# A change to a kernel

A Trainium2 kernel in Tile for eight cores. Each change is traced through the code before it is run; then its result is given, and at the end why.

## The inputs

From the reference program:

~~~python
D_MODEL = 1024
BATCH = 1
SEQ = 256
DEPTH = 2
GRID_W = 64
CTX_LEN = 256
N_GROUPS = 4
GROUP_W = D_MODEL // 4
MIX_W = 4 * GROUP_W
SUB_W = GROUP_W // N_GROUPS
CHUNK = 128
POOL_WINDOWS = (2, 4, 8, 16)
MLA_HEADS = 4
QK_NOPE = 64
QK_ROPE = 32
V_HEAD = 64
QK_HEAD = QK_NOPE + QK_ROPE
Q_LORA = 3 * D_MODEL // 16
KV_LORA = D_MODEL // 8
ROPE_BASE = 10000.0
Q_BLOCK = 128
D_FF = 7 * D_MODEL // 2
N_EXPERTS = 8
TOP_K = 2
N_ADA = 6
EPS = 1e-6
N_DENSE = (DEPTH + 1) // 2
N_MOE = DEPTH // 2
OFF_A = 0
OFF_B = OFF_A + 2 * GROUP_W
OFF_CQ = OFF_B + GROUP_W
OFF_CKV = OFF_CQ + Q_LORA
OFF_CKR = OFF_CKV + KV_LORA
OFF_D = OFF_CKR + QK_ROPE
IN_W = OFF_D + GROUP_W
kernel_name = 'hybrid_parallel_groups_dit_block'
_drawn_inputs = setup_float32
def setup_float32(seed: int = 0) -> dict:
    key = jax.random.key(0)
    ks = iter(jax.random.split(key, 40))
    def nrm(shape, scale):
        return jax.random.normal(next(ks), shape, jnp.float32) * scale
    def gain(shape, noise=0.02):
        return 1.0 + nrm(shape, noise)
    D = D_MODEL
    return {
        'x': nrm((BATCH, SEQ, D), 1.0),
        'c': nrm((BATCH, D), 1.0),
        'ctx': nrm((BATCH, CTX_LEN, D), 1.0),
        'c_ctx': nrm((D,), 1.0),
        'ada_w': nrm((DEPTH, D, N_ADA * D), 0.5 * D ** -0.5),
        'ada_b': nrm((DEPTH, N_ADA * D), 0.02),
        'norm1_g': gain((DEPTH, D)),
        'w_in': nrm((DEPTH, D, IN_W), D ** -0.5),
        'gmlp_norm_g': gain((DEPTH, GROUP_W)),
        'spatial_w': nrm((DEPTH, N_GROUPS, CHUNK, CHUNK), CHUNK ** -0.5),
        'spatial_b': gain((DEPTH, N_GROUPS, CHUNK)),
        'pool_w': nrm((DEPTH, N_GROUPS, SUB_W, SUB_W), SUB_W ** -0.5),
        'pool_scale': gain((DEPTH, GROUP_W), 0.1),
        'q_norm_g': gain((DEPTH, Q_LORA)),
        'w_uq': nrm((DEPTH, Q_LORA, MLA_HEADS * QK_HEAD), Q_LORA ** -0.5),
        'kv_norm_g': gain((DEPTH, KV_LORA)),
        'w_ukv': nrm((DEPTH, KV_LORA, MLA_HEADS * (QK_NOPE + V_HEAD)), KV_LORA ** -0.5),
        'qk_q_g': gain((DEPTH, QK_HEAD)),
        'qk_k_g': gain((DEPTH, QK_HEAD)),
        'fourier_w': nrm((DEPTH, GROUP_W, GROUP_W), GROUP_W ** -0.5),
        'w_out': nrm((DEPTH, MIX_W, D), MIX_W ** -0.5),
        'norm2_g': gain((DEPTH, D)),
        'ffn_w_gate': nrm((N_DENSE, D, D_FF), D ** -0.5),
        'ffn_w_up': nrm((N_DENSE, D, D_FF), D ** -0.5),
        'ffn_w_down': nrm((N_DENSE, D_FF, D), D_FF ** -0.5),
        'router_w': nrm((N_MOE, D, N_EXPERTS), D ** -0.5),
        'moe_w_gate': nrm((N_MOE, N_EXPERTS, D, D_FF), D ** -0.5),
        'moe_w_up': nrm((N_MOE, N_EXPERTS, D, D_FF), D ** -0.5),
        'moe_w_down': nrm((N_MOE, N_EXPERTS, D_FF, D), D_FF ** -0.5),
    }
def setup_float32(seed=0):
    import zlib
    import numpy as np
    out = dict(_drawn_inputs(seed))
    spreads = {}
    factors = {'ctx': 5.045,
     'norm1_g': 4.306,
     'gmlp_norm_g': 8.0,
     'spatial_b': 8.0,
     'pool_scale': 2.672,
     'q_norm_g': 8.0,
     'kv_norm_g': 8.0,
     'qk_q_g': 8.0,
     'qk_k_g': 8.0,
     'norm2_g': 3.465}
    for name, (base, spread) in spreads.items():
        noise = np.random.default_rng([zlib.crc32(name.encode()), seed]).standard_normal(out[name].shape)
        drawn = base * np.exp(spread * noise) if base else spread * noise
        out[name] = jnp.asarray(drawn.astype(out[name].dtype))
    for name, factor in factors.items():
        out[name] = (out[name] * factor).astype(out[name].dtype)
    return out
def setup_inputs():
    return {k: jnp.asarray(v).astype(jnp.bfloat16) for k, v in setup_float32(0).items()}
~~~

## The kernel

This version passes the check below. Parts that the changes do not touch are left out, as marked.

~~~python
import numpy as np
import concourse.bass as bass
from concourse import mybir
from concourse.kernels.custom_comms.mesh import (
    tile_mesh_allgather_device,
    tile_mesh_alltoall_device,
    tile_mesh_reducescatter_device,
)
F32 = mybir.dt.float32
F16 = mybir.dt.float16
BF16 = mybir.dt.bfloat16
AF = mybir.ActivationFunctionType
ALU = mybir.AluOpType
AX = mybir.AxisListType
GROUPS = [list(range(8))]
EPS = 1e-6
D = 1024
KC = 8
# ... lines 19 to 42 left out
def host_tables():
    L = 256
# ... lines 45 to 48 left out
    for r in range(8):
        a, g = r // 4, r % 4
        w = (2, 4, 8, 16)[g]
        lo = np.clip(t - w // 2, 0, L)
        hi = np.clip(t - w // 2 + w, 0, L)
# ... lines 54 to 60 left out
    cc = np.stack([np.cos(angc) / 8.0, -np.sin(angc) / 8.0], 1)
# ... lines 62 to 65 left out
    S = np.concatenate([-np.sin(ra)[:, :, None], np.sin(ra)[:, :, None]], 2).reshape(L, 32)
# ... lines 67 to 92 left out
    pair = ((m_[:, None] // 64 == m_[None] // 64) & (m_[:, None] % 16 == m_[None] % 16)).astype(np.float16)
# ... lines 94 to 105 left out
    return dict(
        t1=t1.astype(np.float16), t2=t2.astype(np.float16),
        selp=selp, tri=tri.astype(np.float16), iota=iota.astype(np.float16),
        pair=pair,
        i16=np.eye(128, dtype=np.float16),
    )
def kernel(tc, ins, outs):
# ... lines 113 to 119 left out
    with contextlib.ExitStack() as es:
# ... lines 121 to 123 left out
        mx = mx_cm.__enter__()
# ... lines 125 to 127 left out
        def sm(shape, dt=F32, name="sm"):
            return ps.tile(shape, dt, tag="sm", name=name)
# ... lines 130 to 135 left out
        es.enter_context(tc.manual_schedule(engines={mybir.EngineType.SP, mybir.EngineType.Pool}))
# ... lines 137 to 140 left out
        i16 = cp.tile([128, 128], F16, name="i16")
# ... lines 142 to 149 left out
        for s, nm in enumerate(("x", "ctx")):
            src = ins[nm][0]
# ... lines 152 to 159 left out
        def load_wi(l):
            wi[l] = mx.tile([128, KC, NW], BF16, name=f"wi{l}", tag="wi")
            win = ins["w_in"][l].rearrange("(k p) n -> p k n", p=128)
            dma(out=wi[l][:, :, OCQ:OKR + 32], in_=win[:, :, OFF_CQ:OFF_D])
        def load_mixer(l):
            win = ins["w_in"][l].rearrange("(k p) n -> p k n", p=128)
            dma(out=wi[l][:, :, OV:OV + 256], in_=win[:, :, 256:512])
            dma(out=wi[l][:, :, OU:OU + 64], in_=win[:, :, bass.ds(grp * 64, 64)])
            uq[l] = mx.tile([128, 2, 128], BF16, name=f"uq{l}", tag="uq")
            dma(out=uq[l][:, 0, 0:96], in_=ins["w_uq"][l, 0:128, :])
            dma(out=uq[l][0:64, 1, 0:96], in_=ins["w_uq"][l, 128:192, :])
            ukv[l] = mx.tile([128, 128], BF16, name=f"ukv{l}", tag="ukv")
            dma(out=ukv[l][:], in_=ins["w_ukv"][l])
            dma(out=wi[l][:, :, OZ:OZ + 64], in_=win[:, :, bass.ds(grp * 64 + OFF_B, 64)])
            dma(out=wi[l][:, :, OZ + 64:OZ + 128], in_=win[:, :, bass.ds(grp * 64 + OFF_D, 64)])
# ... lines 175 to 207 left out
        def gate(ap):
            n = ngate[0]
            ngate[0] += 1
            dma(out=gsc[0:1, n * 4:n * 4 + 1] if ap.dtype == F16 else gsf[0:1, n:n + 1], in_=ap)
        mh = cp.tile([128, 16], F32, name="mh")
# ... lines 213 to 221 left out
        pt = sm([128, 16], F16, name="cT")
# ... lines 223 to 225 left out
        i16bf = cp.tile([128, 128], BF16, name="i16bf")
        nc.vector.tensor_copy(i16bf[:], i16[:])
        pt = sm([128, 44], BF16, name="nT")
# ... lines 229 to 246 left out
        def ada_send(l, sb2, during=None):
            adaR[l] = cp.tile([96, 128], F32, name=f"adaR{l}")
            with tc.collective(replica_groups=GROUPS, shared_outs=[adaR[l][:]], sems=1) as cc:
                cc.remote_dma_broadcast_einops(adaR[l][:], sb2[:], remote_sem=cc.sems[0], repeat="R p f -> S (R p) f")
                if during:
                    during()
                cc.wait_inc(cc.sems[0], 16, acquire=[adaR[l][:]])
        def ada_fin(l):
            adaH[l] = cp.tile([96, 128], F16, name=f"adaH{l}")
            nc.vector.tensor_copy(adaH[l][:], adaR[l][:])
            pt3 = sm([128, 96], name="ada_t3")
            nc.tensor.transpose(pt3[:], adaR[l][:], i32[0:96, 0:96])
            adaT[l] = cp.tile([128, 48, 2], F32, name=f"adaT{l}")
            nc.vector.tensor_copy(adaT[l][:].rearrange("p a b -> p (a b)"), pt3[:])
# ... lines 261 to 273 left out
        xo = []
        for s, nm in enumerate(("x", "ctx")):
            xo.append(mx.tile([128, 256], BF16, name=f"xo{s}"))
# ... lines 277 to 281 left out
        pair = mx.tile([128, 128], F32, name="pair")
# ... lines 283 to 306 left out
        pre = pre_cm.__enter__()
# ... lines 308 to 310 left out
        def mod_vectors(l):
            for w, (sh, sc) in enumerate(((0, 1), (3, 4))):
                for s in range(2):
                    A = cp.tile([128, KC], F32, name=f"A{l}{w}{s}")
                    nc.vector.scalar_tensor_tensor(out=A[:], in0=adaT[l][:, sc * 8:sc * 8 + 8, s], scalar=1.0, in1=ng[:, w, l, :], op0=ALU.add, op1=ALU.mult)
                    modA[l, w, s] = (A, adaT[l][:, sh * 8:sh * 8 + 8, s])
# ... lines 317 to 324 left out
        def gate_bcast(l, i):
            for s in range(2 if l == 0 else 1):
                gb[l, i, s] = mx.tile([128, D], F16, name=f"gb{l}{i}{s}", tag=f"gb{s}")
                bcast_rows(l, (2, 5)[i], s, 128, gb[l, i, s][:])
# ... lines 329 to 353 left out
        for k in range(KC):
# ... lines 355 to 357 left out
            for s in range(2):
                A, B = modA[0, 0, s]
# ... lines 360 to 384 left out
        def prep_tr(l):
            pt = sm([128, 128], BF16, name="wspT")
            nc.tensor.transpose(pt[:], wsp[l][:], i16bf[:])
            wspT = mx.tile([128, 128], BF16, name=f"wspT{l}")
            nc.vector.tensor_copy(wspT[:], pt[:])
            pt = sm([128, 2, 64], BF16, name="fwT")
            for c in range(2):
                nc.tensor.transpose(pt[:, c, :], fw[l][:, c * 128:(c + 1) * 128], i16bf[0:64, 0:64])
            fwT = mx.tile([128, 2, 64], BF16, name=f"fwT{l}")
            nc.vector.tensor_copy(fwT[:], pt[:])
            prep[l] = prep[l] + (wspT, fwT)
        def prep_out(l):
            wspT, fwT = prep[l][3:5]
            w1 = w1t[l]
            pt = bigp()
            for h in range(2):
                for c in range(2):
                    nc.tensor.matmul(pt[h][64:128, :], fwT[:, c, :], wod[l][:, c, h * 512:(h + 1) * 512], start=(c == 0), stop=(c == 1))
            nc.scalar.copy(w1[64:128, 0:512], pt[0][64:128, :])
            nc.scalar.copy(w1[64:128, 512:1024], pt[1][64:128, :])
            prep[l] = prep[l] + (w1,)
# ... lines 406 to 411 left out
        def mixer_body(l, hT, S, part):
# ... lines 413 to 415 left out
            T = S * 128
            V_, A_, G_, M_ = nc.vector, nc.scalar, nc.gpsimd, nc.tensor
# ... lines 418 to 438 left out
            pss = sm([128, 16], name="pss")
            for i in range(4):
                M_.matmul(pss[:, i:i + 1], sqkv[:, i * 128:(i + 1) * 128], oneb[:], start=True, stop=True)
            if l == 0:
                prep_tr(0)
            w8 = wk.tile([128, 2, 4], F32, name="w8")
            V_.tensor_scalar(out=w8[:], in0=pss[:, 0:4].unsqueeze(1).broadcast_to([128, 2, 4]), scalar1=1.0 / 128, scalar2=EPS, op0=ALU.mult, op1=ALU.add)
            r8 = wk.tile([128, 2, 4], F32, name="r8")
            G_.tensor_tensor(out=r8[:].rearrange("p a b -> p (a b)"), in0=w8[:].rearrange("p a b -> p (a b)"), in1=mhp[:], op=ALU.pow)
            sqk = wk.tile([96, 512], BF16, name="sqk")
            A_.activation(sqk[:], pX[0:96, :], AF.Square)
            kg = wk.tile([128, 512], F16, name="kg")
            V_.tensor_tensor(out=kg[:], in0=pX[:], in1=kCS[:], op=ALU.mult)
            pcq = sm([128, 2, T], name="pcq")
            kmm(v3(pcq[:, 0, :]), (OCQ, OCQ + 128), h_own)
            kmm(v3(pcq[0:64, 1, :]), (OCQ + 128, OCQ + 192), h_own)
            for i in range(4):
                M_.matmul(pss[:, 4 + 2 * i:6 + 2 * i], sqk[:, i * 128:(i + 1) * 128], sel2, start=True, stop=True)
            cqT = wk.tile([128, 2, 256], F16, name="cqT")
            A_.activation(cqT[:, 0, 0:T], pcq[:, 0, :], AF.Copy, scale=gc[:, 1:2])
            A_.activation(cqT[0:64, 1, 0:T], pcq[0:64, 1, :], AF.Copy, scale=gc[0:64, 2:3])
            sqc = wk.tile([128, 2, 256], BF16, name="sqc")
            A_.activation(sqc[:, 0, 0:T], pcq[:, 0, :], AF.Square)
            A_.activation(sqc[0:64, 1, 0:T], pcq[0:64, 1, :], AF.Square)
            ssk = pss[:, 4:12].rearrange("p (i j) -> p i j", j=2)
            y4 = wk.tile([128, 4], F32, name="y4")
            V_.scalar_tensor_tensor(out=y4[:], in0=ssk[:, :, 1], scalar=96 * EPS, in1=w8[:, 0, :], op0=ALU.add, op1=ALU.mult)
            V_.tensor_tensor(out=y4[:], in0=y4[:], in1=ssk[:, :, 0], op=ALU.add)
            a4 = wk.tile([128, 4], F32, name="a4")
            G_.tensor_tensor(out=a4[:], in0=y4[:], in1=mhp[:, 0:4], op=ALU.pow)
            pu = sm([64, T], name="pu_")
            kmm(v3(pu[:]), (OU, OU + 64), h_own)
            pq = sm([128, T], name="pq")
            M_.matmul(pq[:], uq[l][:, 0, :], cqT[:, 0, 0:T], start=True, stop=False)
            M_.matmul(pq[:], uq[l][0:64, 1, :], cqT[0:64, 1, 0:T], start=False, stop=True)
            sqq = wk.tile([96, 256], BF16, name="sqq")
            A_.activation(sqq[:, 0:T], pq[0:96, :], AF.Square)
            qg = wk.tile([128, 256], F16, name="qg")
            V_.tensor_tensor(out=qg[:, 0:T], in0=pq[:], in1=qCS[:, 0:T], op=ALU.mult)
            ab = wk.tile([128, 2, 4], F16, name="ab")
            V_.tensor_copy(ab[:, 0, :], a4[:])
            V_.tensor_tensor(out=ab[:, 1, :], in0=a4[:], in1=r8[:, 1, :], op=ALU.mult)
            pBC = sm([128, 4, 128], name="pBC")
            for i in range(4):
                M_.matmul(pBC[0:64, i, :], ab[:, 0, i:i + 1].broadcast_to([128, 64]), i16[:], start=True, stop=True)
                M_.matmul(pBC[64:128, i, :], ab[:, 1, i:i + 1].broadcast_to([128, 64]), i16[:], start=True, stop=True)
            pqa = sm([128, T], name="pqa")
            M_.matmul(pqa[:], dup, qg[:, 0:T], start=True, stop=True)
            qa = wk.tile([128, 256], F16, name="qa")
            A_.copy(qa[:, 0:T], pqa[:])
            kT = wk.tile([128, 512], F16, name="kT")
            V_.tensor_tensor(out=kT[:], in0=kg[:], in1=pBC[:].rearrange("p a b -> p (a b)"), op=ALU.mult)
            for s in own:
                M_.matmul(pss[:, 12 + s:13 + s], sqc[:, 0, s * 128:(s + 1) * 128], oneb[:], start=True, stop=False)
                M_.matmul(pss[:, 12 + s:13 + s], sqc[0:64, 1, s * 128:(s + 1) * 128], oneb[0:64], start=False, stop=True)
                M_.matmul(pss[:, 14 + s:15 + s], sqq[:, s * 128:(s + 1) * 128], oneb[0:96], start=True, stop=True)
            y6 = wk.tile([128, 2, 2], F32, name="y6")
            V_.tensor_scalar(out=y6[:, 1, 0:S], in0=pss[:, 12:12 + S], scalar1=EPS / 192, scalar2=EPS * EPS, op0=ALU.mult, op1=ALU.add)
            V_.scalar_tensor_tensor(out=y6[:, 0, 0:S], in0=pss[:, 14:14 + S], scalar=1.0 / 96, in1=y6[:, 1, 0:S], op0=ALU.mult, op1=ALU.add)
            rq = wk.tile([128, 2, 2], F32, name="rq")
            G_.tensor_tensor(out=rq[:, 0, 0:S], in0=y6[:, 0, 0:S], in1=mhp[:, 0:S], op=ALU.pow)
            uT = wk.tile([64, 256], F32, name="uT")
            A_.activation(uT[:, 0:T], pu[:], AF.Gelu_apprx_tanh)
# ... lines 502 to 507 left out
            for s in own:
                pS = sm([128, 512], name="pS")
                nk, off = (512, 0) if s == 0 else (256, 256)
                M_.matmul(pS[:, 0:nk], qa[:, s * 128:(s + 1) * 128], kT[:, off:512], start=True, stop=True)
                V_.reduce_max(mxv[:, s:s + 1], pS[:, 0:nk], axis=AX.X)
                V_.tensor_scalar(out=nb_[:, s:s + 1], in0=mxv[:, s:s + 1], scalar1=rq[:, 0, s:s + 1], scalar2=-1.0, op0=ALU.mult, op1=ALU.mult)
                A_.activation(P[:, s * 512:s * 512 + nk], pS[:, 0:nk], AF.Exp, bias=nb_[:, s:s + 1], scale=rq[:, 0, s:s + 1], accum_out=ls[:, s:s + 1])
            uv = wk.tile([128, 2, 256], F32, name="uv")
            ssv = wk.tile([128, 2], F32, name="ssv")
            jk = wk.tile([128, 256], BF16, name="jk")
            pvs = []
            for s in own:
                pv = sm([128, 256], name="pv")
                for k in range(KC):
                    M_.matmul(pv[:], hT[:, k, bass.ds(half * 128 + s * 256, 128)], W[:, k, OV:OV + 256], start=(k == 0), stop=(k == KC - 1))
                pvs.append(pv)
            pV = sm([128, 4, 64], name="pV")
            for i in range(4):
                M_.matmul(pV[:, i, :], kvT[:, i * 128:(i + 1) * 128], ukv[l][:, 64:128], start=True, stop=True)
            V = wk.tile([128, 4, 64], F16, name="V")
            V_.tensor_tensor(out=V[:], in0=pV[:], in1=r8[:, 0, :].unsqueeze(2).broadcast_to([128, 4, 64]), op=ALU.mult)
            V_.reciprocal(rl[:, 0:S], ls[:, 0:S])
            dgs = []
            for s in own:
                dg = wk.tile([128, 128], F16, name="dg", bufs=2)
                V_.tensor_scalar(out=dg[:], in0=i16[:], scalar1=rl[:, s:s + 1], scalar2=None, op0=ALU.mult)
                dgs.append(dg)
            pz = sm([128, 4, 128], name="pz")
            nz = 2 * S
            for i in range(nz):
                for k in range(KC):
                    M_.matmul(pz[:, i, :], hT[:, k, i * 128:(i + 1) * 128], W[:, k, OZ:OZ + 128], start=(k == 0), stop=(k == KC - 1))
            for s in own:
                A_.activation(uv[:, s, :], pvs[s][:], AF.Gelu_apprx_tanh)
                A_.activation(jk[:], uv[:, s, :], AF.Square, accum_out=ssv[:, s:s + 1])
            zt = wk.tile([128, 4, 128], F16, name="zt")
            A_.copy(zt[:, 0:nz], pz[:, 0:nz])
# ... lines 545 to 547 left out
            for s in own:
                n = 4 if s == 0 else 2
                pT = sm([128, 4, 128], name="pT")
                for j in range(n):
                    M_.matmul(pT[:, j, :], P[:, s * 512 + j * 128:s * 512 + (j + 1) * 128], dgs[s][:], start=True, stop=True)
                PT = wk.tile([128, 4, 128], F16, name="PT", bufs=2)
                V_.tensor_copy(PT[:, 0:n], pT[:, 0:n])
                PTs.append(PT)
            if l == 0:
                prep_out(0)
            wspT, w1 = prep[l][3], prep[l][5]
            yv = wk.tile([128, 2], F32, name="yv")
            V_.tensor_scalar(out=yv[:, 0:S], in0=ssv[:, 0:S], scalar1=1.0 / 256, scalar2=EPS, op0=ALU.mult, op1=ALU.add)
            G_.tensor_tensor(out=rq[:, 1, 0:S], in0=yv[:, 0:S], in1=mhp[:, 0:S], op=ALU.pow)
            dfs = []
            for s in own:
                pb_ = sm([128, 384], name="pbcs")
                for c in range(2):
                    M_.matmul(pb_[:], zt[:, 2 * s + c, :], bcs[:, c, :], start=(c == 0), stop=(c == 1))
                df = wk.tile([128, 384], F16, name="df", bufs=2)
                A_.copy(df[:], pb_[:])
                dfs.append(df)
            for s in own:
                ch = [0, 1, 2, 3] if s == 0 else [2, 3]
                pO = sm([128, 128], name="pO")
                for j, c in enumerate(ch):
                    M_.matmul(pO[64:128, :], V[:, c, :], PTs[s][:, j, :], start=(j == 0), stop=(j == len(ch) - 1))
                V_.tensor_copy(yT0[64:128, s, :], pO[64:128, :])
            vn = wk.tile([128, 2, 64], F16, name="vn")
            for s in own:
                V_.tensor_scalar(out=vn[:, s, :], in0=uv[:, s, bass.ds(grp * 64, 64)], scalar1=rq[:, 1, s:s + 1], scalar2=None, op0=ALU.mult)
            pm = sm([64, 2, 128], name="pmix")
            for s in own:
                M_.matmul(pm[:, s, :], vn[:, s, :], wspT[:], start=True, stop=True)
            p2s = []
            for s in own:
                p2 = sm([128, 128], name="yb")
                M_.matmul(p2[0:64, :], wpl[l][:], dfs[s][0:64, 0:128], start=True, stop=True)
                M_.matmul(p2[64:128, :], ccm[64:128, 0, :], dfs[s][64:128, 128:256], start=True, stop=False)
                M_.matmul(p2[64:128, :], ccm[64:128, 1, :], dfs[s][64:128, 256:384], start=False, stop=True)
                A_.activation(yT1[:, s, :], p2[:], AF.Copy, scale=gc[:, 5:6])
            mt = wk.tile([64, 2, 128], F32, name="mt")
            for s in own:
                V_.scalar_tensor_tensor(out=mt[:, s, :], in0=pm[:, s, :], scalar=gc[0:64, 6:7], in1=bsp[l][:], op0=ALU.mult, op1=ALU.add)
                V_.tensor_tensor(out=yT0[0:64, s, :], in0=mt[:, s, :], in1=uT[:, s * 128:(s + 1) * 128], op=ALU.mult)
            for s in own:
                G_.memset(part[s][:], 0.0)
            for s in own:
                pv = part[s][:].rearrange("p f n -> p (f n)")
                pt = bigp()
                for h in range(2):
                    hs = slice(h * 512, (h + 1) * 512)
                    M_.matmul(pt[h][:], yT1[:, s, :], w1[:, hs], start=True, stop=False)
                    M_.matmul(pt[h][:], yT0[:, s, :], wo0[l][:, hs], start=False, stop=True)
                    V_.tensor_tensor(out=pv[:, bass.ds(half * 1024 + h * 512, 512)], in0=pt[h][:], in1=gb[l, 0, s][:, h * 512:(h + 1) * 512], op=ALU.mult)
            table(AF.Silu)
            if l == 0:
                for i in (2, 0, 1, 3):
                    G_.memset(dns[i][0:64, 3, :], 0.0)
        def rs_own(part, T, name):
            r = cp.tile([T, D], F16, name=name, tag="rso")
            tile_mesh_reducescatter_device(tc, r[:], part[:], "R (S p) f n -> S (f p) n", sizes={"S": 8}, replica_groups=GROUPS)
            return r
        def resid(r, xo_, T, xn_):
            ss = wk.tile([64, 2], F32, name="nss")
            rs = wk.tile([64, 2], F32, name="nrs")
            junk = wk.tile([64, D], F16, name="njunk", tag="junk")
            for h in range(2):
                hs = slice(h * 512, (h + 1) * 512)
                nc.vector.tensor_tensor(out=xn_[0:T, hs], in0=r[0:T, hs], in1=xo_[:, hs], op=ALU.add)
                nc.scalar.activation(junk[0:T, hs], xn_[0:T, hs], AF.Square, accum_out=ss[0:T, h:h + 1])
            nc.vector.tensor_scalar(out=rs[0:T, 0:1], in0=ss[0:T, 0:1], scalar1=ss[0:T, 1:2], scalar2=EPS * D, op0=ALU.add, op1=ALU.add)
# ... lines 620 to 663 stand in the diff
        def to_feature(ag, T, l, w, o):
            for s in range(2):
                A, B = modA[l, w, s]
                for k in range(KC):
                    pt = sm([128, 256], F16, name="agT")
                    for f in range(2):
                        nc.tensor.transpose(pt[:, f * 128:(f + 1) * 128], ag[:, 2 * s + f, k * 128:(k + 1) * 128], i16[:])
                    modulate((k + s) % 2, o[:, k, s * 256:(s + 1) * 256], pt[:], A[:, k:k + 1], B[:, k:k + 1])
        def gate_up(gu, h, fT):
            sg = wk.tile([128, 4, 512], F16, name="sg")
            for i in range(4):
                pg = sm([128, 512], name="pg")
                for k in range(KC):
                    nc.tensor.matmul(pg[:], gu[:, k, i * 128:(i + 1) * 128], h[:, k, :], start=(k == 0), stop=(k == KC - 1))
                lo = (i - 1) % 4
                nc.scalar.activation(sg[64:128, lo, :], pg[0:64, :], AF.Silu)
                if i < 3:
                    nc.scalar.activation(sg[0:64, i, :], pg[64:128, :], AF.Silu)
                else:
                    nc.vector.tensor_tensor(out=fT[64:128, 3, :], in0=sg[64:128, 3, :], in1=pg[64:128, :], op=ALU.mult)
            for i in range(3):
                pu = sm([128, 512], name="pu")
                for k in range(KC):
                    nc.tensor.matmul(pu[:], gu[:, k, 512 + i * 128:512 + (i + 1) * 128], h[:, k, :], start=(k == 0), stop=(k == KC - 1))
                nc.vector.tensor_tensor(out=fT[:, i, :], in0=sg[:, i, :], in1=pu[:], op=ALU.mult)
        pre_cm.__exit__(None, None, None)
        part0 = [mx.tile([128, 2, D], F16, name=f"part0{s}", tag=f"part{s}") for s in range(2)]
        gate_bcast(0, 0)
        mix_cm = tc.sbuf_pool(name="mix0", bufs=1, reuse_waits="tile")
        wk = mix_cm.__enter__()
# ... lines 694 to 705 stand in the diff
        moe_w[1] = load_moe(1)
        ffn_cm = tc.sbuf_pool(name="ffn", bufs=1, reuse_waits="tile")
        wk = ffn_cm.__enter__()
        h2T = mx.tile([128, KC, 512], F16, name="h2T", tag="hT")
        to_feature(ag0, 64, 0, 1, h2T)
        fT = wk.tile([128, 4, 512], F16, name="fT")
        nc.gpsimd.memset(fT[0:64, 3, :], 0.0)
# ... lines 713 to 719 stand in the diff
                for h in range(2):
                    for c in range(4):
# ... lines 722 to 734 stand in the diff
        x1r = mx.tile([32, D], F32, name="x1r", tag="rcv0")
        for a in range(2):
            for h in range(4):
                dma(out=x1r[a * 16:(a + 1) * 16, h * 256:(h + 1) * 256], in_=xr[0][a * 64 + h * 16:a * 64 + h * 16 + 16, :])
        moe_w[2] = load_moe(2)
        moe_w[3] = load_moe(3)
        ng2 = mx.tile([32, D], BF16, name="ng2", tag="xo")
        dma(out=ng2[:], in_=ins["norm2_g"][1:2, :].broadcast_to([32, D]))
        rwt = cp.tile([128, KC, 8], BF16, name="rwt")
        dma(out=rwt[:], in_=ins["router_w"][0].rearrange("(k p) e -> p k e", p=128))
        selp = cp.tile([96, 128], F32, name="selp")
        dma(out=selp[:], in_=tabs["selp"][bass.ds(pid, 1)].rearrange("o p q -> (o p) q"))
        tri = cp.tile([128, 128], F16, name="tri")
        dma(out=tri[:], in_=tabs["tri"][:, :])
        iota = cp.tile([128, 513], F16, name="iota")
        dma(out=iota[:], in_=tabs["iota"][:, :])
        h3T = mx.tile([128, KC, 512], F16, name="h3T", tag="hT")
        to_feature(ag1, 64, 1, 0, h3T)
        part1 = mx.tile([128, 2, D], F16, name="part1", tag="part0")
        mix_cm = tc.sbuf_pool(name="mix1", bufs=1, reuse_waits="tile")
# ... lines 755 to 759 left out
        Abc = mx.tile([32, D], F16, name="Abc", tag="gb0")
        Bbc = mx.tile([32, D], F16, name="Bbc", tag="gb1")
        bcast_rows(1, 4, 0, 32, Abc[:])
        nc.vector.scalar_tensor_tensor(out=Abc[:], in0=Abc[:], scalar=1.0, in1=ng2[:], op0=ALU.add, op1=ALU.mult)
        bcast_rows(1, 3, 0, 32, Bbc[:])
        x3 = cp.tile([32, D], F32, name="x3")
        rs_ = resid(r2, x1r[:], 32, x3)
        hn = cp.tile([32, D], F16, name="hn")
        nc.vector.tensor_scalar(out=hn[:, 0:640], in0=x3[:, 0:640], scalar1=rs_, scalar2=None, op0=ALU.mult)
        nc.scalar.activation(hn[:, 640:1024], x3[:, 640:1024], AF.Copy, scale=rs_)
        hms = cp.tile([32, D], F16, name="hms")
        nc.vector.tensor_tensor(out=hms[:], in0=hn[:], in1=Abc[:], op=ALU.mult)
        pt = sm([128, KC, 32], F16, name="hoT")
        for k in range(KC):
            nc.tensor.transpose(pt[:, k, :], hn[:, k * 128:(k + 1) * 128], i16[0:32, 0:32])
        hoT = cp.tile([128, KC, 32], F16, name="hoT")
        A2, B2 = modA[1, 1, 0]
        nc.vector.tensor_tensor(out=hoT[:], in0=pt[:], in1=A2[:].unsqueeze(2).broadcast_to([128, KC, 32]), op=ALU.mult)
        nc.vector.tensor_tensor(out=hoT[:], in0=hoT[:], in1=B2.unsqueeze(2).broadcast_to([128, KC, 32]), op=ALU.add)
        nc.vector.tensor_tensor(out=hms[:], in0=hms[:], in1=Bbc[:], op=ALU.add)
        mx_cm.__exit__(None, None, None)
        mo = es.enter_context(tc.sbuf_pool(name="mo", bufs=1, reuse_waits="tile"))
        for i in (4, 5):
            gus.append(mo.tile([128, KC, 896], BF16, name=f"gu{i}"))
# ... lines 784 to 790 stand in the diff
        for k in range(KC):
            nc.tensor.matmul(pl[:], hoT[:, k, :], rwt[:, k, :], start=(k == 0), stop=(k == KC - 1))
        lg = mo.tile([32, 8], F32, name="lg")
        m8 = mo.tile([32, 8], F32, name="m8")
        ro = mo.tile([32, 26], F16, name="ro")
        mk = mo.tile([32, 8], F32, name="mk")
        dd = mo.tile([32, 1], F32, name="dd")
        onesf = mo.tile([128, 8], F32, name="onesf")
        cs = mo.tile([32, 8], F32, name="cs")
        nc.vector.memset(onesf[:], 1.0)
        with tc.collective(replica_groups=GROUPS, shared_outs=[hm[:], rt[:], x3c[:]], sems=3) as cc:
            inc_h = cc.remote_dma_broadcast_einops(hm[:], hms[:], remote_sem=cc.sems[0], repeat="R (f q) n -> S (R q) f n", sizes={"q": 16})
            nc.vector.tensor_copy(lg[:], pl[:])
            nc.vector.max(m8[:], lg[:])
            nc.vector.tensor_scalar(out=mk[:], in0=lg[:], scalar1=m8[:, 1:2], scalar2=None, op0=ALU.is_ge)
            nc.vector.tensor_scalar(out=ro[:, 0:8], in0=lg[:], scalar1=m8[:, 0:1], scalar2=None, op0=ALU.is_ge)
            nc.vector.tensor_tensor(out=dd[:], in0=m8[:, 1:2], in1=m8[:, 0:1], op=ALU.subtract)
            nc.vector.tensor_tensor_scan(cs[:], onesf[0:32, 0:8], mk[:], 0.0, ALU.mult, ALU.add)
            nc.vector.tensor_tensor(out=ro[:, 8:16], in0=mk[:], in1=ro[:, 0:8], op=ALU.subtract)
            nc.vector.tensor_copy(ro[:, 24:25], dd[:])
            nc.vector.tensor_tensor(out=ro[:, 16:24], in0=cs[:], in1=mk[:], op=ALU.subtract)
            nc.vector.tensor_tensor(out=ro[:, 25:26], in0=dd[:], in1=ro[:, 24:25], op=ALU.subtract)
            inc_r = cc.remote_dma_broadcast_einops(rt[:], ro[:], remote_sem=cc.sems[1], repeat="R (f q) n -> S (R q) f n", sizes={"q": 16})
            inc_x = cc.remote_dma_broadcast_einops(x3c[:], x3[:], remote_sem=cc.sems[2], rearrange="R (f q) (S d) -> S (R q) f d", sizes={"q": 16})
            cc.wait_inc(cc.sems[1], inc_r, acquire=[rt[:]])
            cc.wait_inc(cc.sems[0], inc_h, acquire=[hm[:]])
            cc.wait_inc(cc.sems[2], inc_x, acquire=[x3c[:]])
        P = mo.tile([128, 8, 2, 256], BF16, name="Pe", tag="Pe")
        us = mo.tile([128, 3, 256], F16, name="us")
        nc.gpsimd.memset(us[:], 0.0)
        nc.scalar.activation(P[:, :, 0, 128:256], iota[:, 0:128].unsqueeze(1).broadcast_to([128, 8, 128]), AF.Copy, scale=0.0)
        fes = [mo.tile([128, 4, 256], BF16, name=f"fe{i}") for i in range(2)]
        sgs = [mo.tile([128, 4, 256], F16, name=f"sg{i}") for i in range(2)]
        for i in range(2):
            nc.vector.memset(fes[i][0:64, 3, :], 0.0)
            nc.scalar.activation(sgs[i][:], iota[:, 0:256].unsqueeze(1).broadcast_to([128, 4, 256]), AF.Copy, scale=0.0)
        nc.gpsimd.memset(dns[4][0:64, 3, :], 0.0)
        nc.gpsimd.memset(dns[5][0:64, 3, :], 0.0)
        gate(rt[0:1, 0, 0:1])
        moe_w[4] = load_moe(4, 2)
        moe_w[5] = load_moe(5)
        pt = sm([128, 128], name="g2p")
        nc.tensor.matmul(pt[:], selp[:], adaR[1][:], start=True, stop=True)
        g2c = mo.tile([128, 128], F32, name="g2c")
        nc.scalar.copy(g2c[:], pt[:])
        mm = mo.tile([128, 2, 8], F16, name="mm")
        nc.vector.tensor_tensor(out=mm[:], in0=rt[:, :, 0:8], in1=rt[:, :, 8:16], op=ALU.add)
        pp = sm([128, 6, 8], name="pos")
        T_, O_ = tri, ones
        def acc(dst, terms):
            for n, (a_, b_) in enumerate(terms):
                nc.tensor.matmul(dst, a_[:], b_, start=(n == 0), stop=(n == len(terms) - 1))
        lt = [rt[:, a, 16:24] for a in range(2)]
        acc(pp[:, 4, :], [(O_, mm[:, 0]), (O_, mm[:, 1])])
        acc(pp[:, 5, :], [(O_, lt[0]), (O_, lt[1])])
        acc(pp[:, 0, :], [(T_, mm[:, 0])])
        acc(pp[:, 1, :], [(O_, mm[:, 0]), (T_, mm[:, 1])])
        acc(pp[:, 2, :], [(T_, mm[:, 0]), (O_, lt[0]), (O_, lt[1])])
        acc(pp[:, 3, :], [(O_, mm[:, 0]), (T_, mm[:, 1]), (O_, lt[0]), (O_, lt[1])])
        pps = mo.tile([128, 6, 8], F32, name="pps")
        nc.vector.tensor_copy(pps[:], pp[:])
        pp = pps
        ci = mo.tile([1, 16], mybir.dt.int32, name="ci")
        nc.vector.tensor_scalar(out=ci[:, 0:8], in0=pp[0:1, 4, :], scalar1=8.0, scalar2=None, op0=ALU.max)
        nc.vector.tensor_copy(ci[:, 8:16], pp[0:1, 5, :])
        lm = mo.tile([128, 2, 8], F32, name="lm")
        nc.vector.scalar_tensor_tensor(out=lm[:], in0=pp[:, 0:2, :], scalar=1.0, in1=mm[:], op0=ALU.add, op1=ALU.mult)
# ... lines 858 to 863 left out
        pm_cm = tc.psum_pool(name="pm", bufs=1, reuse_waits="tile")
        pm_ = pm_cm.__enter__()
        banks = [pm_.tile([128, 4, 256], F32, name=f"pmb{i}") for i in range(4)]
        pk = mo.tile([128, 8, 768], F16, name="pk", tag="pk")
        why = "each count is clamped to at least 8 and at most every one of the 256 tokens picks an expert once; offsets sum to at most 512"
        def regs(eng, lo, n, mn, mx_):
            return nc.values_load_multi_w_load_instructions(ci[0:1, lo:lo + n], engines=[eng], min_val=mn, max_val=mx_, skip_runtime_bounds_check_because=why)[1]
# ... lines 871 to 888 left out
        def R(e):
# ... lines 890 to 893 left out
        def gatherX(e):
            shapes(e)
            XT = mo.tile([128, KC, 256], BF16, name="XT", tag="XT", bufs=3)
            for h in range(2):
                px = R(max(e - 1, 0))[2 + h]
                for k4 in range(4):
                    k = h * 4 + k4
                    for a in range(2):
                        nc.tensor.matmul(px[:, k4, :].shape_from_register(pe_s[e]), hm[:, a, k * 128:(k + 1) * 128], P[:, e, a, :].shape_from_register(pe_s[e]), start=(a == 0), stop=(a == 1))
                xo_ = XT[:, h * 4:h * 4 + 4, :]
# ... lines 904 to 907 left out
            return XT
        def gateup(e, XT):
            gu = moe_w[e][0]
            sr = pe_s[e]
            pg, pu = R(e)[0:2]
            fe, sg = fes[e % 2], sgs[e % 2]
            for i in range(4):
                for k in range(KC):
                    nc.tensor.matmul(pg[:, i, :].shape_from_register(sr), gu[:, k, i * 128:(i + 1) * 128], XT[:, k, :].shape_from_register(sr), start=(k == 0), stop=(k == KC - 1))
# ... lines 917 to 920 left out
            for i in range(3):
                for k in range(KC):
                    nc.tensor.matmul(pu[:, i, :].shape_from_register(sr), gu[:, k, 512 + i * 128:640 + i * 128], XT[:, k, :].shape_from_register(sr), start=(k == 0), stop=(k == KC - 1))
            nc.scalar.activation(us[:].shape_from_register(ac_s[e][0]), pu[:, 0:3, :].shape_from_register(ac_s[e][0]), AF.Copy)
            nc.vector.tensor_tensor(out=fe[:, 0:3, :], in0=sg[:, 0:3, :], in1=us[:], op=ALU.mult)
        def down(e):
            dn, fe, sr = moe_w[e][1], fes[e % 2], pe_s[e]
            for h in range(2):
                py = R(min(e + 1, 7))[2 * h]
# ... lines 930 to 933 left out
                if h == 0:
                    nc.scalar.copy(pk[:, 0:4, bass.ds(offA[e], 256)], py[:])
                else:
                    nc.vector.tensor_copy(pk[:, 4:8, bass.ds(offD[e], 256)], py[:])
        def zero(i):
            nc.scalar.activation(banks[i][:], iota[:, 0:256].unsqueeze(1).broadcast_to([128, 4, 256]), AF.Copy, scale=0.0)
        zero(0)
        zero(1)
        XT = {0: gatherX(0)}
# ... lines 943 to 946 left out
        gateup(0, XT[0])
        XT[1] = gatherX(1)
        sp = mo.tile([128, 2, 2, 8], F32, name="sp")
        s12 = mo.tile([128, 2, 2], F32, name="s12")
        gg = mo.tile([128, 2, 2], F32, name="gg")
        gd = mo.tile([128, 2, 2], F32, name="gd")
        eul = mo.tile([128, 4], F32, name="eul")
        nc.gpsimd.memset(eul[:, 0:2], float(np.e))
        nc.gpsimd.memset(eul[:, 2:4], -1.0)
        nc.gpsimd.tensor_tensor(out=gd[:, :, 0], in0=rt[:, :, 24], in1=rt[:, :, 25], op=ALU.add)
        nc.gpsimd.tensor_tensor(out=gd[:, :, 0], in0=eul[:, 0:2], in1=gd[:, :, 0], op=ALU.pow)
        nc.gpsimd.tensor_scalar(out=gd[:, :, 1], in0=gd[:, :, 0], scalar1=1.0, scalar2=None, op0=ALU.add)
        nc.gpsimd.tensor_tensor(out=gg[:, :, 0], in0=gd[:, :, 1], in1=eul[:, 2:4], op=ALU.pow)
        nc.gpsimd.tensor_tensor(out=gg[:, :, 1], in0=gd[:, :, 0], in1=gg[:, :, 0], op=ALU.mult)
        for w in range(2):
            nc.vector.tensor_tensor(out=sp[:, :, w, :], in0=pp[:, 2:4, :], in1=rt[:, :, w * 8:w * 8 + 8], op=ALU.mult)
        nc.vector.tensor_reduce(out=s12[:], in_=sp[:], axis=AX.X, op=ALU.add)
        PG = mo.tile([128, 2, 512], F16, name="PG")
        PG2 = mo.tile([128, 512], F16, name="PG2")
        for a in range(2):
            nc.gpsimd.tensor_scalar(out=PG[:, a, :], in0=iota[:, 0:512], scalar1=s12[:, a, 0:1], scalar2=gg[:, a, 0:1], op0=ALU.is_equal, op1=ALU.mult)
            nc.gpsimd.tensor_scalar(out=PG2[:], in0=iota[:, 0:512], scalar1=s12[:, a, 1:2], scalar2=gg[:, a, 1:2], op0=ALU.is_equal, op1=ALU.mult)
            nc.gpsimd.tensor_tensor(out=PG[:, a, :], in0=PG[:, a, :], in1=PG2[:], op=ALU.add)
        for e in range(8):
            if e < 7:
                gateup(e + 1, XT[e + 1])
            if e < 6:
                XT[e + 2] = gatherX(e + 2)
            down(e)
# ... lines 976 to 1011 stand in the diff
~~~

## The check

Each version is built for the chip and then run in the instruction-level simulator with its race detector on. The run must end, and the outputs must be finite and agree with the reference within bounds. A version can fail by a data race, a semaphore race, a deadlock, NaN or inf, wrong values, a read of memory that it has not written, or a refusal by the build. The simulator fills memory that was never written with NaN and refuses most reads of bytes that still belong to an earlier tile. Tile gives a tile its slot at its first write; tiles of one tag take their slots in the order in which the code first writes them, while other ready work may be reordered; a deadlock over slots is found when the kernel is built.

## Change 1, to the kernel above

~~~diff
--- before.py
+++ after.py
@@ -620,44 +620,82 @@
             nc.vector.tensor_scalar(out=rs[0:T, 0:1], in0=rs[0:T, 0:1], scalar1=1.0 / D, scalar2=None, op0=ALU.mult)
             nc.gpsimd.tensor_tensor(out=rs[0:T, 1:2], in0=rs[0:T, 0:1], in1=mh[0:T, 0:1], op=ALU.pow)
             return rs[0:T, 1:2]
-        def reduce_norm(s, rcv, xs, xd):
-            pr = sm([128, 256], name="pr")
-            for q in range(5):
-                nc.tensor.matmul(pr[:], i16[:], rcv[:, q, :], start=(q == 0), stop=(q == 4))
-            t = mx.tile([128, 256], F32, name="rsum", tag=f"rsum{s}")
-            nc.vector.tensor_tensor(out=t[:], in0=rcv[:, 5, :], in1=rcv[:, 6, :], op=ALU.add)
-            nc.vector.tensor_tensor(out=t[:], in0=t[:], in1=rcv[:, 7, :], op=ALU.add)
-            nc.vector.tensor_tensor(out=t[:], in0=t[:], in1=xs[:], op=ALU.add)
-            nc.vector.tensor_tensor(out=xd[:], in0=pr[:], in1=t[:], op=ALU.add)
-            st = mx.tile([128, 4], F32, name="rst", tag=f"rst{s}")
-            jk = mx.tile([128, 256], F16, name="rjk", tag=f"rjk{s}")
-            nc.scalar.activation(jk[:], xd[:], AF.Square, accum_out=st[:, 0:1])
-            pq = sm([128, 1], name="pq_")
-            nc.tensor.matmul(pq[:], pair[:], st[:, 0:1], start=True, stop=True)
-            nc.vector.tensor_scalar(out=st[:, 1:2], in0=pq[:], scalar1=1.0 / D, scalar2=EPS, op0=ALU.mult, op1=ALU.add)
-            nc.gpsimd.tensor_tensor(out=st[:, 2:3], in0=st[:, 1:2], in1=mh[:, 0:1], op=ALU.pow)
-            xn_ = mx.tile([128, 256], F16, name="rxn", tag=f"rxn{s}")
-            nc.vector.tensor_scalar(out=xn_[:], in0=xd[:], scalar1=st[:, 2:3], scalar2=None, op0=ALU.mult)
-            return xn_
-        def exchange(l, parts, xs, xd, make, between):
+        def exchange(l, parts, base, xd, make, late=None):
             rcv = [mx.tile([128, 8, 256], F16, name=f"rcv{l}{s}", tag=f"rcv{s}") for s in range(2)]
             ag = mx.tile([128, 4, D], F16, name=f"ag{l}", tag="ag")
             ags = [ag[:, 2 * s:2 * s + 2, :] for s in range(2)]
-            with tc.collective(replica_groups=GROUPS, shared_outs=[rcv[0][:], rcv[1][:], ag[:]], sems=4) as cc:
+            pr, st, tt, xn_ = {}, {}, {}, {}
+            V_, A_, G_, M_ = nc.vector, nc.scalar, nc.gpsimd, nc.tensor
+            ident = i16bf if l == 0 else i16
+            def pre(s):
+                pr[s] = sm([128, 256], name="pr")
+                st[s] = mx.tile([128, 4], F32, name="rst", tag=f"rst{s}")
+                tt[s] = mx.tile([128, 256], F16, name="rsum", tag=f"rsum{s}")
+                for n, b in enumerate(base[s]):
+                    M_.matmul(pr[s][:], ident[:], b[:], start=(n == 0), stop=False)
+            def tsum(s):
+                V_.tensor_tensor(out=tt[s][:], in0=rcv[s][:, 5, :], in1=rcv[s][:, 6, :], op=ALU.add)
+                V_.tensor_tensor(out=tt[s][:], in0=tt[s][:], in1=rcv[s][:, 7, :], op=ALU.add)
+            def acc(s, lo, hi):
+                for q in range(lo, hi):
+                    M_.matmul(pr[s][:], i16[:], rcv[s][:, q, :], start=False, stop=False)
+                if hi == 5:
+                    M_.matmul(pr[s][:], i16[:], tt[s][:], start=False, stop=True)
+            def sq(s):
+                jk = mx.tile([128, 256], F16, name="rjk", tag=f"rjk{s}")
+                A_.activation(jk[:], pr[s][:], AF.Square, accum_out=st[s][:, 0:1])
+            def stat(s):
+                pq = sm([128, 1], name="pq_")
+                M_.matmul(pq[:], pair[:], st[s][:, 0:1], start=True, stop=True)
+                V_.tensor_scalar(out=st[s][:, 1:2], in0=pq[:], scalar1=1.0 / D, scalar2=EPS, op0=ALU.mult, op1=ALU.add)
+                G_.tensor_tensor(out=st[s][:, 2:3], in0=st[s][:, 1:2], in1=mh[:, 0:1], op=ALU.pow)
+            def scale(s):
+                xn_[s] = mx.tile([128, 256], F16, name="rxn", tag=f"rxn{s}")
+                V_.tensor_scalar(out=xn_[s][:], in0=pr[s][:], scalar1=st[s][:, 2:3], scalar2=None, op0=ALU.mult)
+            with tc.manual_schedule(), tc.collective(replica_groups=GROUPS, shared_outs=[rcv[0][:], rcv[1][:], ag[:]], sems=4) as cc:
                 def a2a(s):
                     make(s)
                     return cc.remote_dma_broadcast_einops(rcv[s][:], parts[s][:], remote_sem=cc.sems[s], rearrange="R (S p) f (h n) -> S (f h p) R n", sizes={"p": 16, "h": 4})
-                def gat(s, xn_):
-                    return cc.remote_dma_broadcast_einops(ags[s], xn_[:], remote_sem=cc.sems[2 + s], repeat="R (f h q) n -> S (R q) f (h n)", sizes={"q": 16, "h": 4})
-                incs = [a2a(s) for s in range(2)]
-                between()
+                def gat(s):
+                    scale(s)
+                    return cc.remote_dma_broadcast_einops(ags[s], xn_[s][:], remote_sem=cc.sems[2 + s], repeat="R (f h q) n -> S (R q) f (h n)", sizes={"q": 16, "h": 4})
+                incs = [a2a(0)]
+                if l == 0:
+                    pre(0)
+                    pre(1)
+                incs.append(a2a(1))
                 cc.wait_inc(cc.sems[0], incs[0], acquire=[rcv[0][:]])
                 if l == 0:
                     cc.wait_inc(cc.sems[1], incs[1], acquire=[rcv[1][:]])
-                inc_a = [gat(0, reduce_norm(0, rcv[0], xs[0], xd[0]))]
-                if l == 1:
+                    gate(rcv[0][0:1, 0, 0:1])
+                    load_wi(1)
+                else:
+                    pre(0)
+                    pre(1)
+                tsum(0)
+                acc(0, 0, 5)
+                sq(0)
+                if l == 0:
+                    acc(1, 0, 3)
+                    tsum(1)
+                    stat(0)
+                    acc(1, 3, 5)
+                    sq(1)
+                    inc_a = [gat(0)]
+                    stat(1)
+                    inc_a.append(gat(1))
+                else:
+                    late()
+                    stat(0)
+                    inc_a = [gat(0)]
                     cc.wait_inc(cc.sems[1], incs[1], acquire=[rcv[1][:]])
-                inc_a.append(gat(1, reduce_norm(1, rcv[1], xs[1], xd[1])))
+                    tsum(1)
+                    acc(1, 0, 5)
+                    sq(1)
+                    stat(1)
+                    inc_a.append(gat(1))
+                for s in range(2 if l == 0 else 1):
+                    V_.tensor_copy(xd[s][:], pr[s][:])
                 for s in range(2):
                     cc.wait_inc(cc.sems[2 + s], inc_a[s], acquire=[ags[s]])
             return ag
@@ -694,12 +732,11 @@
         mixer(0, hT, 2, part0)
         mix_cm.__exit__(None, None, None)
         wk = mx
-        load_wi(1)
-        load_mixer(1)
         xr = [mx.tile([128, 256], F32, name=f"xr{s}") for s in range(2)]
-        ag0 = exchange(0, part0, xo, xr, lambda s: None, lambda: None)
+        ag0 = exchange(0, part0, [[xo[0]], [xo[1]]], xr, lambda s: None)
         ada_send(1, ada(1))
         gate(ag0[0:1, 3, 0:1])
+        load_mixer(1)
         load_gains(1)
         load_out(1)
         moe_w[0] = load_moe(0)
@@ -713,7 +750,14 @@
         gate_up(ffw[0], h2T, fT)
         gate_bcast(0, 1)
         partf = [mx.tile([128, 2, D], F16, name=f"partf{s}", tag=f"part{s}") for s in range(2)]
+        xhl = [[mx.tile([128, 256], F16, name=f"x{n}{s}") for n in "hl"] for s in range(2)]
+        for s in range(2):
+            nc.vector.tensor_copy(xhl[s][0][:], xr[s][:])
+            nc.vector.tensor_tensor(out=xhl[s][1][:], in0=xr[s][:], in1=xhl[s][0][:], op=ALU.subtract)
+        ada_fin(1)
+        mod_vectors(1)
         prep[1] = prep_weights(1)
+        prep_tr(1)
         def ffn_down(s):
             for f in range(2 * s, 2 * s + 2):
                 pt = bigp()
@@ -722,13 +766,8 @@
                         nc.tensor.matmul(pt[h][:], fT[:, c, f * 128:(f + 1) * 128], ffw[1][:, c, h * 512:(h + 1) * 512], start=(c == 0), stop=(c == 3))
                 for h in range(2):
                     nc.vector.tensor_tensor(out=partf[s][:, f % 2, h * 512:(h + 1) * 512], in0=pt[h][:], in1=gb[0, 1, s][:, h * 512:(h + 1) * 512], op=ALU.mult)
-        def between1():
-            ada_fin(1)
-            mod_vectors(1)
-            gate_bcast(1, 0)
-            prep_tr(1)
-            prep_out(1)
-        ag1 = exchange(1, partf, xr, xr, ffn_down, between1)
+        ag1 = exchange(1, partf, xhl, xr, ffn_down, lambda: gate_bcast(1, 0))
+        prep_out(1)
         ffn_cm.__exit__(None, None, None)
         wk = mx
         gate(ag1[0:1, 3, 0:1])
@@ -784,7 +823,7 @@
             dns.append(mo.tile([128, 4, D], BF16, name=f"dn{i}"))
         gate(r2[0:1, 0:1])
         load_moe(4, 1)
-        hm = mo.tile([128, 2, D], F16, name="hm")
+        hm = mo.tile([128, 2, D], F16, name="hm", tag="hm")
         rt = mo.tile([128, 2, 26], F16, name="rt")
         x3c = mo.tile([128, 2, 128], F32, name="x3c")
         pl = sm([32, 8], name="lg")
@@ -976,36 +1015,41 @@
             if e < 2:
                 moe_w[e + 6] = load_moe(e + 6)
         pm_cm.__exit__(None, None, None)
-        pm_ = es.enter_context(tc.psum_pool(name="pe", bufs=2, reuse_waits="tile"))
+        pm_ = es.enter_context(tc.psum_pool(name="pe", bufs=1, reuse_waits="tile"))
         PGT = mo.tile([128, 4, 256], F16, name="PGT")
+        yD = mo.tile([128, 8, 512], F16, name="yD", tag="Pe")
+        ysum = [mo.tile([128, 2, 256], F16, name=f"ysum{h}") for h in range(2)]
+        ysl = [mo.tile([128, 2, 128], F16, name=f"ysl{h}") for h in range(2)]
+        fo = mo.tile([128, 2, 128], BF16, name="fo")
+        fin = mo.tile([128, 8, 256], BF16, name="fin", tag="hm")
+        fin2 = mo.tile([128, 2, D], BF16, name="fin2", tag="XT", bufs=3)
         for c in range(4):
-            pt = pm_.tile([128, 256], F16, tag="A", name="pgt")
+            pt = pm_.tile([128, 256], F16, tag="A", name="pgt", bufs=2)
             for a in range(2):
                 nc.tensor.transpose(pt[:, a * 128:(a + 1) * 128], PG[:, a, c * 128:(c + 1) * 128], i16[:])
             nc.scalar.copy(PGT[:, c, :], pt[:])
-        yD = mo.tile([128, 8, 512], F16, name="yD", tag="Pe")
-        pt = pm_.tile([128, 4, 128], F32, tag="A", name="ytp")
-        ysl = mo.tile([128, 4, 128], F16, name="ysl")
-        with tc.collective(replica_groups=GROUPS, shared_outs=[yD[:]], sems=2) as cc:
+        with tc.manual_schedule(), tc.collective(replica_groups=GROUPS, shared_outs=[yD[:], fin[:]], sems=3) as cc:
             incs = [cc.remote_dma_broadcast_einops(yD[:, :, h * 256:(h + 1) * 256], pk[:, :, h * 256:(h + 1) * 256], remote_sem=cc.sems[h], rearrange="R p S c -> S p R c") for h in range(2)]
             for h in range(2):
                 cc.wait_inc(cc.sems[h], incs[h], acquire=[yD[:, :, h * 256:(h + 1) * 256]])
-        for c in range(4):
-            for q in range(8):
-                nc.tensor.matmul(pt[:, c, :], yD[:, q, c * 128:(c + 1) * 128], i16[:], start=(q == 0), stop=(q == 7))
-            if c % 2:
-                nc.vector.tensor_copy(ysl[:, c - 1:c + 1, :], pt[:, c - 1:c + 1, :])
-        pf = pm_.tile([128, 2, 128], F32, tag="A", name="pf")
-        for a in range(2):
-            for c in range(4):
-                nc.tensor.matmul(pf[:, a, :], PGT[:, c, a * 128:(a + 1) * 128], ysl[:, c, :], start=(c == 0), stop=(c == 3))
-        ft = mo.tile([128, 2, 128], F32, name="ft")
-        nc.vector.tensor_tensor(out=ft[:], in0=pf[:], in1=g2c[:].unsqueeze(1).broadcast_to([128, 2, 128]), op=ALU.mult)
-        fo = mo.tile([128, 256], BF16, name="fo")
-        nc.vector.tensor_tensor(out=fo[:].rearrange("p (a n) -> p a n", a=2), in0=ft[:], in1=x3c[:], op=ALU.add)
-        fin = mo.tile([128, 8, 256], BF16, name="fin", tag="pk")
-        tile_mesh_allgather_device(tc, fin[:], fo[:], "R p f -> S p R f", replica_groups=GROUPS)
-        fin2 = mo.tile([128, 2, D], BF16, name="fin2", tag="XT", bufs=3)
+            pf = [pm_.tile([128, 128], F32, name=f"pf{a}") for a in range(2)]
+            for h in range(2):
+                hs = slice(h * 256, (h + 1) * 256)
+                pt = pm_.tile([128, 2, 128], F32, name=f"ytp{h}")
+                nc.vector.tensor_tensor(out=ysum[h][:], in0=yD[:, 4:6, hs], in1=yD[:, 6:8, hs], op=ALU.add)
+                for c in range(2):
+                    for q in range(6):
+                        src = yD[:, q, h * 256 + c * 128:h * 256 + (c + 1) * 128] if q < 4 else ysum[h][:, q - 4, c * 128:(c + 1) * 128]
+                        nc.tensor.matmul(pt[:, c, :], src, i16[:], start=(q == 0), stop=(q == 5))
+                nc.vector.tensor_tensor(out=ysl[h][:], in0=pt[:], in1=g2c[:].unsqueeze(1).broadcast_to([128, 2, 128]), op=ALU.mult)
+            for h in range(2):
+                for a in range(2):
+                    for c in range(2):
+                        nc.tensor.matmul(pf[a][:], PGT[:, 2 * h + c, a * 128:(a + 1) * 128], ysl[h][:, c, :], start=(h == 0 and c == 0), stop=(h == 1 and c == 1))
+            for a in range(2):
+                nc.vector.tensor_tensor(out=fo[:, a, :], in0=pf[a][:], in1=x3c[:, a, :], op=ALU.add)
+            inc = cc.remote_dma_broadcast_einops(fin[:], fo[:].rearrange("p a n -> p (a n)"), remote_sem=cc.sems[2], repeat="R p f -> S p R f")
+            cc.wait_inc(cc.sems[2], inc, acquire=[fin[:]])
         for a in range(2):
             nc.vector.tensor_copy(fin2[:, a, :].rearrange("p (r d) -> p r d", r=8), fin[:, :, a * 128:(a + 1) * 128])
             dma(out=out[0, a * 128:(a + 1) * 128, :], in_=fin2[:, a, :])
~~~

### Trace

1. Hunks in order.
 - Hunk 1: `reduce_norm` goes. `exchange` takes `base` and `late`, opens `tc.manual_schedule()`, and accumulates into `pr[s]` ("sm" PSUM). It uses `tt` (F16, tag `rsum{s}`), `st`, `rxn{s}`, sems 0 to 3, and a new `gate(rcv[0]...)` plus `load_wi(1)` for l=0.
 - Hunk 2: `load_wi(1)` leaves its old place; `load_mixer(1)` moves behind the `ag0` gate.
 - Hunk 3: adds `xhl` (four F16 tiles); `ada_fin(1)`, `mod_vectors(1)` and `prep_tr(1)` move before the exchange.
 - Hunk 4: `gate_bcast(1, 0)` becomes `late`; `prep_out(1)` follows the exchange.
 - Hunk 5: `hm` gets tag "hm".
 - Hunk 6: the tail is one collective with three sems, pool "pe" with bufs=1, `fin` on tag "hm", the gate multiply moved to `ysl`, and new `ysum`.

2. Is the sum in `pr` complete? For l=0, s=0, `pre(0)` runs one matmul with `start=True`, identity `i16bf` times `xo[0]`; both are BF16.
 - `tsum(0)` makes rcv 5+6, then +7. `acc(0, 0, 5)` adds q=0..4, then `tt[0]` with `stop=True`. That is base plus eight partials.
 - For s=1, `acc(1, 0, 3)` adds q=0,1,2 and skips the tail because `hi` is 3. `tsum(1)` follows, then `acc(1, 3, 5)` adds q=3,4 and `tt[1]`. Complete.
 - For l=1, `xhl[s]` gives n=0 (start) and n=1, high plus low parts, both F16 with `i16`. Complete as well.

3. Can two open groups clear each other? `pr[0]` and `pr[1]` are open together. The Trainium skill says a first matmul clears the bits of its whole 2 KiB bank on the quadrants it writes. Each `sm` call makes its own tile and a PSUM tile is padded to a bank, so pr0, pr1 and `pq` sit in different banks.

4. Do the "sm" slots suffice? At l=0 pr0 and pr1 live until the `xd` copies; at l=1 only pr0 does, and pr1 lives until `scale(1)`. Beside them come `pq` and whatever `bcast_rows` takes in `late()`.
 - In the mixer at l=0, `pss` lives while the two `prep_tr` tiles, `pcq`, `pq`, `pBC` and `pqa` come and go, and `pu_` comes. At one point `pvs[0]`, `pvs[1]`, `pV` and `pz` can be held together: `pz` is first written after both `pv`, which are read after it. PE order there allows at least three held slots.
 - The exchange needs two held plus a transient one. The bodies of `bcast_rows` and `bigp` are left out; nothing printed makes a cycle.

5. Does the fixed order in `exchange` block itself? For l=0 the DVE order is tsum0, tsum1, stat0's `tensor_scalar`, scale0, stat1's `tensor_scalar`, scale1, copies.
 - PE: base0, base1, acc0, acc1 q0..2, pq0, acc1 q3,4 and tt1, pq1. `pq0` needs `sq(0)` on ScalarE, which needs only acc0. `tt1` needs tsum1, which needs only sem 1, already waited for.
 - Pool: pow0, then pow1; `gat(0)` needs scale0, and scale0 needs pow0. No edge points backward.
 - For l=1, `gat(0)` precedes the wait on sems[1]; `a2a(1)` was issued on every core before either wait. Each peer therefore supplies its increments.
 - `late()` reads `adaH[1]`, written by the moved `ada_fin(1)` before the exchange, whose `adaR[1]` came from `ada_send(1, ...)`. Its target takes tag `gb0`, whose old tile `gb[0,1,0]` is last read in `ffn_down(0)`, issued earlier in `a2a(0)`.

6. Who writes `xr` now, and when? `V_.tensor_copy(xd[s][:], pr[s][:])` runs for both s at l=0, before `xhl` reads them. At l=1 only `xr[0]` is rewritten; the later reader is `xr[0]` alone, in the `x1r` loads. The F16 low part `xr - xh` keeps about 22 bits, so values stay close.

7. Are the moved loads in front of their readers? `load_wi(1)` creates `wi[1]` inside exchange 0; `load_mixer(1)` fills its own columns after it, and the second mixer reads both later.
 - Tag "wi" is free because the mixer at l=0 stands before the exchange.
 - `prep_tr(1)` directly follows `prep[1] = prep_weights(1)`, and `prep_out(1)` finds `prep[1][3:5]`. It still precedes `mixer` at l=1.
 - The additional `gate` call advances `ngate` by one. `gsc` is F16 for this call, at column `n * 4`. Its width is in a part left out.

8. PSUM in the tail: pool "pe" holds A twice, pf0, pf1, ytp0, ytp1: six banks. The "pm" pool held four tiles of 4 x 256 x 4 = 4096 bytes, two banks each, all eight, and it is closed before. Six fit.
 - `pf[a]`: start at h=0, c=0; stop at h=1, c=1. The a=1 start hits another bank, so a=0's group survives.
 - `pt[:, c, :]`: c=1 starts after c=0 has stopped. The bits are cleared but the data stays, as the Trainium skill's PSUM page has it.

9. Is the tail's arithmetic the same? For q<4 the source is `yD[:, q]`; q=4 and 5 take `ysum`, which hold 4+6 and 5+7. Eight sources, each once. For h=1, c=1 the columns are 384 to 512, matching `PGT[:, 3, ...]`.
 - The gate `g2c` formerly scaled token rows and now scales slot rows, so it must be equal on every partition. `g2c` is `selp` times `adaR[1]`; the old code applied the same [128,128] to both token blocks a=0 and a=1, and batch is 1 with one modulation vector, so each partition must hold the same row. The table itself is left out.
 - The residual `x3c[:, a, :]` is added in F32 before the BF16 write.

10. Does `fin` collide with `hm`? Both are 4096 bytes per partition. `hm` is read last by the matmuls of `gatherX(7)`, issued at e=5. `fin` is in `shared_outs`, so its slot is claimed on entering the collective, after those reads. `yD` on "Pe" has the same last reader. `fin2` on "XT" has three buffers, and XT tiles end with the expert loop. `fin` is read after `cc.wait_inc(cc.sems[2], inc, ...)`; sems 0, 1 and 2 each serve one transfer.

11. Operands: the DVE reads `pr`, `pt` and `pf` with at most an SBUF second input, so one PSUM tensor at most. Pool touches `st`, `mh` in SBUF only. No low-precision reduction is added; `accum_out` still goes to F32 `st`.

12. Space: the mx pool gains 4 x 512 for `xhl` and loses 2 x 512 for `rsum`, so 1024 bytes more. The mo pool gains 2 x 1024 for `ysum` and loses 1024 for `ft`, also 1024 more. The totals cannot be formed, since cp and other tiles are left out; growth is small.

13. Weighing: no step leads to a certain failure. The riskiest new access is the peers' write into `fin` over `hm`, closed by `shared_outs=[yD[:], fin[:]]` and by the last read of `hm` at e=5. What is left is the unseen width of `gsc` and the SBUF margin. The forecast is a pass, with a build refusal over space as the main alternative.

Verdict before the run: it passes the check (chance of passing: 75 in 100).

### Result

The version passed the check.

## Why change 1 passed

A near version deadlocked:

~~~text
concourse.bass_interp.DeadlockException: Deadlock detected!
Tile fin_2868 (needed by I-2888, InstRemoteDMABroadcastHostgenTriggerAnt from kernel.py::1031) is waiting for a slot of tag 'pk' of pool 'mo' (bufs=1); all of that tag's slots are held by pk_1762.
If the tiles on a line above must be live at the same time, raise bufs= for their tag or give some of them another tag.
Core 0, ins I-2889, InstRegisterAlu from kernel.py::1031 deadlocked waiting for instruction I-2888, InstRemoteDMABroadcastHostgenTriggerAnt from kernel.py::1031 to start in instruction I-2889
[cut]
~~~

From that version to this one:

~~~diff
--- before.py
+++ after.py
@@ -824,5 +824,5 @@
         gate(r2[0:1, 0:1])
         load_moe(4, 1)
-        hm = mo.tile([128, 2, D], F16, name="hm")
+        hm = mo.tile([128, 2, D], F16, name="hm", tag="hm")
         rt = mo.tile([128, 2, 26], F16, name="rt")
         x3c = mo.tile([128, 2, 128], F32, name="x3c")
@@ -1022,5 +1022,5 @@
         ysl = [mo.tile([128, 2, 128], F16, name=f"ysl{h}") for h in range(2)]
         fo = mo.tile([128, 2, 128], BF16, name="fo")
-        fin = mo.tile([128, 8, 256], BF16, name="fin", tag="pk")
+        fin = mo.tile([128, 8, 256], BF16, name="fin", tag="hm")
         fin2 = mo.tile([128, 2, D], BF16, name="fin2", tag="XT", bufs=3)
         for c in range(4):
~~~

The riskiest place is the slot of `fin`. The code lists it in `shared_outs=[yD[:], fin[:]]`, so the collective needs its slot on entry, before anything is sent; the message supports this. The deciding rule is that a tile in a one-slot tag waits until the old tile's last use, read or write, is done; the message shows such a wait.

In the near version `fin` has `tag="pk"`. The two sends inside the same collective read `pk[:, :, h * 256:(h + 1) * 256]`. The message says `fin_2868`, needed by trigger I-2888, waits for the slot held by `pk_1762`. Counted from the hunk header, which puts `ysl` on line 1022, the message's line 1031 is the `with ... tc.collective(...)` line and the sends begin on line 1032, so the trigger belongs to the entry. The sends carry `rearrange=`, so they are pushes that read this core's own `pk`. They stand behind the entry and still keep `pk` alive, so the cycle cannot open.

Here `hm` and `fin` share `tag="hm"`. The last reads of `hm` are the matmuls of `gatherX(7)`, issued at e=5 and before the collective; both tiles are 4096 bytes per partition. The slot frees without help from the collective, and only then may peers push into it.

In the kernel before the change `fin` also had `tag="pk"`. It was safe because `tile_mesh_allgather_device` was a separate, later collective, opened after the sends had read `pk`.

On a chip. No chip run of this version is shown, and a pass in the simulator leaves that open.

The trace in hindsight. The forecast was right. Step 10 decided it: `fin` is claimed "on entering the collective, after those reads", and `hm` has no reader inside. It did not consider what a slot still read by the sends would do, though its rule gives that answer. The pass settles the doubts of step 4 (sm slots), step 7 (width of `gsc`) and step 12 (space) for the build and simulator. Steps 4, 5, 7 and 9 rested partly on left-out lines: `bcast_rows`, `bigp`, `gsc`, the layer-1 mixer call and the `selp` table. Recounted: six banks, 4096 bytes, 1024 bytes net in each pool, eight sources each once. Two sentences of the trace say too much, though neither changes the forecast. Step 11 says that no low-precision reduction is added: no reduction instruction is, but `tt` is now F16 where `rsum` was F32, and `ysum` adds in F16 what the PE used to sum, so part of each cross-core sum is now rounded to F16; the pass shows that this stays within the bounds. Step 5 calls sem 1 "already waited for": `cc.wait_inc` by default executes nothing and holds no engine, and it is `tsum(1)` and the other later accesses of `rcv[1]` that wait for the count; the order it derives still has no cycle.

To carry over. When two collectives are merged into one and a later output joins `shared_outs`, check that the tile whose slot it reuses has its last use before the merged collective, not among that collective's own sends.
